# A change to a kernel

A Trainium2 kernel in raw Bass. Each change is traced through the code before it is run; then its result is given, and at the end why.

## The inputs

From the reference program:

~~~python
D_MODEL = 1024
BATCH = 1
SEQ = 256
DEPTH = 1
MOBA_HEADS = 8
HEAD_DIM = 64
MOBA_WIDTH = MOBA_HEADS * HEAD_DIM
MOBA_BLOCK = 256
MOBA_TOPK = 3
MOBA_Q_CHUNK = 32
ROPE_THETA = 500000.0
ROPE_DIM = HEAD_DIM // 4
RWKV_HEADS = 8
RWKV_WIDTH = RWKV_HEADS * HEAD_DIM
RWKV_DECAY_LORA = 64
RWKV_AAA_LORA = 64
RWKV_GATE_LORA = 128
RWKV_SHIFT_WIDTH = 3 * RWKV_WIDTH + RWKV_DECAY_LORA + RWKV_AAA_LORA + RWKV_GATE_LORA
GN_EPS = 64e-5
IN_SIZES = (MOBA_WIDTH, MOBA_WIDTH, MOBA_WIDTH, RWKV_SHIFT_WIDTH, 2 * D_MODEL)
IN_WIDTH = sum(IN_SIZES)
PEER_HEADS = 8
PEER_NKEYS = 128
PEER_EXPERTS = PEER_NKEYS * PEER_NKEYS
PEER_QDIM = 256
PEER_HALF = PEER_QDIM // 2
PEER_TOPK = 16
PEER_CHUNK = 128
RMS_EPS = 1e-6
NEG_INF = -1e30
DEPTH_2 = 2
N_A = DEPTH_2 // 2
N_B = DEPTH_2 - N_A
H_A = 4
DK_A = D_MODEL // H_A
DV_A = 2 * DK_A
WIDTH_A = H_A * DV_A
CHUNK = 128
ROPE_BASE_A = 10000.0
H_B = 16
QK_NOPE = 128
QK_ROPE = 64
V_HEAD = 128
Q_LORA = 768
KV_LORA = 512
Q_BLOCK = 128
def setup_inputs(seed=0):
    out = dict(first_inputs(seed))
    for name, value in second_inputs(seed + 1).items():
        if name != "x":
            out[name + "_2"] = value
    return out
def setup_inputs(seed=0):
    import zlib
    import numpy as np
    out = dict(_drawn_inputs(seed))
    spreads = {}
    factors = {'b_ada': 3.608,
     'norm1_g': 5.059,
     'q_norm_g': 8.0,
     'k_norm_g': 8.0,
     'rwkv_w2': 6.539,
     'rwkv_k_k': 7.695,
     'rwkv_k_a': 4.041,
     'rwkv_ln_g': 8.0,
     'rwkv_ln_b': 32.715,
     'norm2_g': 3.908,
     'b_q_norm_2': 8.0,
     'kv_norm_2': 8.0}
    for name, (base, spread) in spreads.items():
        noise = np.random.default_rng([zlib.crc32(name.encode()), seed]).standard_normal(out[name].shape)
        drawn = base * np.exp(spread * noise) if base else spread * noise
        out[name] = __import__('jax').numpy.asarray(drawn.astype(out[name].dtype))
    for name, factor in factors.items():
        out[name] = (out[name] * factor).astype(out[name].dtype)
    return out
~~~

## The kernel

This version passes the check below. Parts that the changes do not touch are left out, as marked.

~~~python
import concourse.bass as bass
from concourse import mybir
from concourse.alu_op_type import AluOpType as ALU
from contextlib import ExitStack
import numpy as np
F32 = mybir.dt.float32
F32R = mybir.dt.float32r
I32 = mybir.dt.int32
U32 = mybir.dt.uint32
ACT = mybir.ActivationFunctionType
AX = mybir.AxisListType
P = 128
T = 256
# ... lines 14 to 17 left out
for _n, _w in (("ones", 128), ("sel", 1), ("inv", 1), ("eps", 4), ("ident", 128), ("blk", 128), ("rotA", 128),
               ("rotB", 128), ("mXd", 128), ("mXo", 128), ("mYd", 128), ("m32s", 128), ("m32i", 128), ("mask3", 384),
               ("iota", 128), ("spread", 128)):
# ... lines 21 to 34 left out
WEIGHTS = {
    "ada": (8, 2, 8), "adr": (2, 8, 16), "in_wag": (8, 2, 1), "in_rkv": (8, 2, 6), "in_v": (8, 2, 2), "in_qk": (8, 2, 4),
    "in_g": (8, 2, 8), "pm": (4, 4, 2), "pr": (4, 4, 2), "wo": (8, 2, 4), "wq": (8, 2, 8), "sub": (1, 16, 1),
# ... lines 38 to 44 left out
FEW, MANY = 3, 6
PIECE = 2048
NS = 2
BASE = MANY * PIECE
PEER_BASE = FEW * PIECE
ARENA = 36200
# ... lines 51 to 58 left out
def front_order():
    dots = iter([x for j in range(16) for x in (("adr", j), None)])
    seq = []
    for u, x in enumerate(of_chunks("in_wag", (0,)) + of_chunks("in_rkv", KRV)):
        seq += [x] + [next(dots) for _ in range(ZDOTS[u])]
    units = of_chunks("in_v", range(2)) + [None]
    qk = iter(of_chunks("in_qk", range(4)))
    for _ in range(4):
        units += [None, next(qk)]
    units = iter(units + list(qk) + of_chunks("in_g", range(8)))
    seq += [next(units) for _ in range(5)]
    for d, u in zip(sum(DOTS, ()), sum(UNITS, ())):
        seq += [next(units) for _ in range(u)] + [next(dots) for _ in range(d)]
    seq += list(units)
    assert next(dots, 0) == 0
# ... lines 74 to 90 left out
    kt, nf, _ = WEIGHTS[CHUNKS[c][0]]
# ... lines 92 to 119 left out
def chunk_before(c):
    s = chunk_slot(c)
    return next((b for b in range(c - 1, -1, -1) if chunk_slot(b) == s), None)
# ... lines 123 to 135 left out
        self.at, self.bank, self.zero, self.dry = {}, {}, zero, True
    def on(self, name):
        if self.dry:
            return self.at.get(name, (self.zero, 1))
        return self.at[name]
class Lane:
    def __init__(self, q, sem, marks):
        self.q, self.sem, self.marks, self.n, self.met = q, sem, marks, 0, {}
    def wait_ge(self, sem, v):
        if v > self.met.get(sem.name, 0):
            self.met[sem.name] = v
            self.q.wait_ge(sem, v)
    def up(self, name=None):
        self.n += 1
        if name is not None:
            self.mark(name)
        return self.sem, 1
    def mark(self, name):
        self.marks.at[name] = (self.sem, self.n)
    def last(self):
        return self.sem, self.n
# ... lines 157 to 159 left out
    def take(self, n):
        o = self.at
        self.at += n
        assert self.at <= self.hi, (self.at, self.hi)
        return self.t[:, o:o + n]
# ... lines 165 to 168 left out
def bc(ap, n):
    return ap.unsqueeze(1).broadcast_to([P, n, T])
# ... lines 171 to 176 left out
class Mem:
    def __init__(self, nc, ctx, D, out):
# ... lines 179 to 183 left out
        self.ar, self.con, self.vec = sbuf("ar", [P, ARENA]), sbuf("con", [P, C1W]), sbuf("vec", [P, VECW])
# ... lines 185 to 190 left out
        self.pe_done, self.dve_done, self.act_done, self.pool_done = (
            sem(n) for n in ("pe_done", "dve_done", "act_done", "pool_done"))
        self.vec_load, self.x_load, self.con_load, self.lora_loads, self.c_load, self.table_loads, self.stored = (
            sem(n) for n in ("vec_load", "x_load", "con_load", "lora_loads", "c_load", "table_loads", "stored"))
        self.gate_stored, self.gate_loaded = ([sem(f"gate{i}_{n}") for i in range(k)] for n, k in (("stored", 2), ("loaded", 4)))
        self.far = nc.dram_tensor("far_gates", [P, 64 * T], F32, kind="Internal").ap()
# ... lines 197 to 202 left out
    def cst(self, name, lo=0, hi=None):
        o, w = C1[name]
        return self.con[:, o + lo:o + (w if hi is None else hi)]
    def vc(self, name, i=0, n=1):
        o, _ = VEC[name]
        return self.vec[:, o + i:o + i + n]
    def m4(self, name):
        return self.cst(name).unsqueeze(1).broadcast_to([P, 4, P])
    def tile(self, name):
        return self.ps[self.marks.bank.get(name, 0)][:, :]
    def chunk(self, c):
        s = chunk_slot(c)
        o = s * PIECE if c >= LATER or s < FEW else self.extra_at + (s - FEW) * PIECE
        return self.ar[:, o:o + chunk_size(c)]
    def loaded(self, c):
        return self.slot_loaded[chunk_slot(c)], 16 * ROUND[c]
    def front(self):
        ar = self.ar
        A = Arena(ar, FEW * PIECE, ARENA)
        self.cA, self.sA, self.tS = A.take(T), A.take(T), A.take(256).rearrange("p (q i) -> p q i", q=4)
        self.cwide = ar[:, A.at:A.at + 1024]
# ... lines 224 to 231 left out
        self.XN = ar[:, xn_at:xn_at + 2048].rearrange("p (k t) -> p k t", k=8)
        self.XM = ar[:, xn_at + 2048:xn_at + 4096].rearrange("p (k t) -> p k t", k=8)
# ... lines 234 to 240 left out
        R = Arena(ar, prep_at, A.at)
# ... lines 242 to 247 left out
        L = Arena(ar, lora_at, lora_at + 1536)
# ... lines 249 to 254 left out
        S = Arena(ar, places_at, A.at)
# ... lines 256 to 261 left out
        Q = Arena(ar, st_at, st_at + 2048)
# ... lines 263 to 265 left out
        self.sqH, self.rsH = ar[:, places_at:places_at + 2048].rearrange("p (k t) -> p k t", k=8), self.Ysq[:, 0, :]
        self.MIX = ar[:, prep_at:prep_at + 2048].rearrange("p (k t) -> p k t", k=8)
# ... lines 268 to 272 left out
    def peer(self):
        ar, RH, RL = self.ar, self.RH, self.RL
        third = 32 * T
        self.H = ar[:, PEER_BASE:PEER_BASE + 3 * third].rearrange("p (i t) -> p i t", t=T)
        at = PEER_BASE + 2 * third
        self.Qp = Arena(ar, at, ARENA).tiles(16)
        self.S = ar[:, at + 4096:at + 8192].rearrange("p (a g n) -> p a g n", a=2, g=16)
        M = Arena(ar, at, at + 4096)
        self.cand = M.take(2048).rearrange("p (h x) -> p h x", h=8)
        self.top = M.take(256).rearrange("p (g k) -> p g k", g=16)
        self.ti = M.take(256).bitcast(U32).rearrange("p (g k) -> p g k", g=16)
        self.tif = M.take(256).rearrange("p (h a k) -> p h a k", h=8, a=2)
        self.bs = M.take(128).rearrange("p (h k) -> p h k", h=8)
        self.bj = M.take(128).bitcast(U32).rearrange("p (h k) -> p h k", h=8)
        self.raw, self.fi = M.take(128).bitcast(U32), M.take(128)
        self.res = [[M.take(128) for _ in range(3)] for _ in range(2)]
        B = Arena(ar, PEER_BASE + 3 * third, ARENA)
# ... lines 290 to 297 stand in the diff
    def layer_a(self):
        B = Arena(self.ar, BASE, ARENA)
        K2B = B.take(512)
        self.keep = B.at
        K2 = B.take(2048)
        self.K2, self.K2B = K2, K2B
        self.cosA, self.sinA, self.dec = K2[:, 0:T], K2[:, T:2 * T], K2[:, 512:2048]
        self.cosB, self.sinB = K2B[:, 0:T], K2B[:, T:2 * T]
        self.QK = B.tiles(16)
        self.V2 = B.take(4096).rearrange("p (t f) -> p t f", t=2)
        self.Gs = B.tiles(16)
        self.tb = [B.tiles(4) for _ in range(2)]
        self.sgA = [B.tiles(2) for _ in range(2)]
        self.PT = [B.take(384) for _ in range(4)]
        self.meanA, self.rsdA = B.take(T), B.take(T)
        self.diag = [B.take(128) for _ in range(8)]
# ... lines 314 to 316 left out
    def layer_b(self):
        B = Arena(self.ar, self.keep, ARENA)
        self.kr, self.Kn = B.tiles(2), B.tiles(16)
        self.V3 = B.take(4096).rearrange("p (t f) -> p t f", t=2)
        self.Qr = B.tiles(8)
        at = B.at
        self.Qn = B.tiles(16)
        Bn = Arena(self.ar, at, B.at)
        self.lat, self.Ql, self.sq6 = Bn.tiles(4), Bn.tiles(6), Bn.tiles(6)
        self.rsdB, self.meanB = B.take(T), B.take(T)
        self.sr = B.tiles(2)
        self.sgB = [B.tiles(2) for _ in range(2)]
        self.att3 = [B.take(384) for _ in range(3)], [B.take(384) for _ in range(2)]
        self.GB = B.tiles(16)
        self.lnB = flat(self.V3)[:, 0:2048].rearrange("p (k t) -> p k t", k=8)
class Feed:
    def __init__(self, split):
        self.split, self.issued, self.taken, self.ni, self.nt = split, 0, 0, 0, 0
    def take(self):
        while self.issued < len(CHUNKS) and self.ni - self.nt < NS and self.issued - self.taken < FEW:
            name, j = CHUNKS[self.issued]
            if name not in RAW:
                if self.split is not None:
                    self.split(self.ni, name, j)
                self.ni += 1
            self.issued += 1
        n = self.nt
        if CHUNKS[self.taken][0] not in RAW:
            self.nt += 1
# ... lines 346 to 352 stand in the diff
    s = n % NS * PIECE
    src, h, l = (x.rearrange("p (k f) -> p k f", k=kt)
                 for x in (m.chunk(c), m.WH[:, s:s + kt * nf * P], m.WL[:, s:s + kt * nf * P]))
    half = max(kt // 2, 1)
    return c, src, h, l, ((0, half), (half, kt))
def half_over(n, i):
    def size(x):
        kt, nf, _ = WEIGHTS[SPLIT[x][0]]
        return kt * nf
    return i if size(n) == size(n - NS) else 1
# ... lines 363 to 366 left out
        for _ in range(2 * nf - 1):
# ... lines 368 to 376 left out
        for _ in range(3):
# ... lines 378 to 382 left out
def with_dots(steps, dots):
    for n in ZDOTS:
        next(steps)
# ... lines 386 to 390 left out
def some(steps, n=1):
    for _ in range(n):
        next(steps, None)
def finish(steps):
    for _ in steps:
        pass
def beside(main, side, ratio):
    due = 0.0
    for _ in main:
        due += ratio
        while due >= 1:
            due -= 1
            next(side, None)
def tensor_program(q, m):
    p = Lane(q, m.pe_done, m.marks)
    on, cst, small = m.marks.on, m.cst, m.small
    ident, ones, blk = cst("ident"), cst("ones"), cst("blk")
    RH, RL = m.RH, m.RL
    feed = Feed(None)
    ring, side = {"ids": list(range(7)), "at": 0}, {"ids": [5, 6], "at": 0}
    holder = {}
# ... lines 412 to 417 stand in the diff
    def bank(name, of=ring):
        b = of["ids"][of["at"] % len(of["ids"])]
        of["at"] = (of["at"] + 1) % len(of["ids"])
        return give(b, name)
    def mm(o, pairs, start=True, stop=True, skip=False):
        for i, (l, r) in enumerate(pairs):
            ins = q.matmul(o, l, r, start=start and i == 0, stop=stop and i == len(pairs) - 1, skip_group_check=skip)
        return ins
    def mm3(o, trip, start=True, stop=True, skip=False):
# ... lines 427 to 429 left out
        return mm(o, pairs, start, stop, skip)
    def take():
        n = feed.take()
        name, j = SPLIT[n]
        _, _, h, l, halves = split_views(m, n, name, j)
        return n, h, l, halves
# ... lines 436 to 484 left out
    def colsum(tile, x, nk, need):
        p.wait_ge(*on(need))
        mm(bank(tile)[:, 0:T], [(ones, x[:, k, :]) for k in range(nk)]).then_inc(*p.up(tile))
    def tile_sums(tag, f, last, sq, x=None):
# ... lines 489 to 492 left out
        if x is not None:
            mm(b[:, 0:T], [(ones, x[:, f, :])], start=f == 0, stop=f == last, skip=True)
        ins = mm(b[:, T:2 * T], [(ones, sq[:, f, :])], start=f == 0 and x is None, stop=f == last, skip=True)
        if f == last:
            ins.then_inc(*p.up((tag, "sums")))
    def blksum(tag, src, need):
        s2 = flat(src)
        for f in range(2):
            b = bank((tag, f))
            p.wait_ge(*on(need))
            mm(b, [(blk, s2[:, f * 512:(f + 1) * 512])]).then_inc(*p.up((tag, f)))
    def head_sums(o, src, ts, need):
        p.wait_ge(*on(need))
        for k in range(4):
            ins = mm(o[32 * k:32 * k + 32, 0:ts.stop - ts.start], [(blk[:, 0:P:4], src[:, k, ts])])
        return ins
    def spread(tag, rows, need):
        w = rows.shape[1]
        banks = [bank((tag, f)) for f in range(0, 4, 2)]
        p.wait_ge(*on(need))
        for g in range(2):
            if g == 1:
                p.wait_ge(*p.last())
            for f, o in zip(range(0, 4, 2), banks):
                s = slice(32 * (f + g), 32 * (f + g) + 32)
                mm(o[:, g * w:(g + 1) * w], [(cst("spread")[s, :], rows[s, :])]).then_inc(*p.up((tag, f)))
    def ada(j):
# ... lines 520 to 525 left out
        for k in range(8):
            s = slice(32 * (k % 4), 32 * (k % 4) + 32)
            ins = mm(b[s, 0:256], [(m.cw[:, k, :], w[:, k, :])], start=k < 4, stop=k >= 4)
        ins.then_inc(*p.up(("ada", j)))
    def ada_sum(j):
        p.wait_ge(*on(("out", ("ada", j))))
        b = bank(("ada sum", j))
        for f in range(2):
            ins = mm(b[:, f:f + 1], [(m.ada_rows[j % 2][:, f * P:(f + 1) * P], cst("sel"))])
        ins.then_inc(*p.up(("ada sum", j)))
    def attention(tag, heads, dv, parts, vof, base, pts, scs, need):
        def scores(h):
# ... lines 538 to 541 left out
            mm(b[:, 0:128], [(x[:, 0:128], k[:, 0:128]) for x, k in pr])
            mm(b[:, 128:384], [(x[:, 128:256], k[:, 0:256]) for x, k in pr]).then_inc(*p.up((tag, "sc", h)))
# ... lines 544 to 549 left out
        def values(h):
# ... lines 551 to 553 left out
            mm(b[o:o + dv, 0:256], [(vof(h, 0), pts[h % 2][:, 0:256])], stop=False)
            mm(b[o:o + dv, 128:256], [(vof(h, 1), pts[h % 2][:, 256:384])], start=False).then_inc(*p.up((tag, "va", h)))
# ... lines 556 to 574 left out
    def quads(tag, hf, ls, rs, *need):
# ... lines 576 to 580 left out
        for k in range(4):
            for i, g in enumerate(gs):
                ins = mm(b4(banks[i])[:, k, :], [(ls(g, k), rs(g, k))])
                if k == 3:
                    ins.then_inc(*p.up((tag, g)))
    def halves_of(tag, hf, w, ls, rs, need):
# ... lines 587 to 590 left out
        for k in range(4):
            for i, g in enumerate(gs):
                lo = 64 * (g % 2)
                ins = mm(banks[i][lo:lo + 64, k * w:(k + 1) * w], [(ls(g, k), rs(g, k))])
                if k == 3:
                    ins.then_inc(*p.up((tag, g)))
    def pair(hf):
# ... lines 598 to 625 left out
        quads("ar", hf, of(m.be), of(m.rd))
# ... lines 627 to 631 left out
        for g in gs:
            b = bank(("xv", g))
            p.wait_ge(*on(("out", ("yk", g))))
            for k in range(4):
                ins = mm(b[:, k * 64:k * 64 + 64], [(Yk(g, k), cols(vT, g, k))])
# ... lines 637 to 650 left out
        for g in gs:
# ... lines 652 to 654 left out
            for k in range(4):
                ins = mm(b[:, k * 64:k * 64 + 64], [(R(g, k), m.places[g % 2][1][:, k, :])])
# ... lines 657 to 659 left out
    def states():
        ST, U, WT = m.ST, m.U0, m.WT
        beT, kdT, vT = (m.turned[n] for n in ("be", "kd", "v"))
        for c in range(8):
            hf, rb = c // 4, 32 * (c % 4)
            cs = slice(c * 32, c * 32 + 32)
            def outer(bs, lhs, rhs, start):
                for k in range(4):
                    for par in range(2):
                        f = slice(k * P + 64 * par, k * P + 64 * par + 64)
                        ins = mm(bs[64 * par:64 * par + 64, k * 64:k * 64 + 64], [(lhs[rb:rb + 32, hf, f], rhs(par, k, f))],
# ... lines 671 to 676 left out
            for par in range(2):
# ... lines 678 to 681 left out
                for k in range(4):
                    ins = mm(b[rb:rb + 32, k * 64:k * 64 + 64], [(WT[lo:lo + 64, k, cs], ST[lo:lo + 64, c, k, :])])
                ins.then_inc(*p.up(("ws", c, par)))
            yield
            if c < 7:
                p.wait_ge(*on(("out", ("ws", c, 1))))
                outer(bs, beT, lambda par, k, f: U[rb:rb + 32, hf, par, k, :], False).then_inc(*p.up(("state mm", c)))
            if c % 4 == 3:
# ... lines 690 to 692 left out
                for g in gs:
                    p.wait_ge(*on(("out", ("ar", g))))
                for k in range(4):
                    for i, g in enumerate(gs):
                        lo = 64 * i
                        mm(banks[i][lo:lo + 64, k * P:(k + 1) * P], [(U[:, hf, i, k, :], m.AR[g][:, k, :])],
                           start=k == 0, stop=False, skip=True)
                for k in range(4):
                    for x in range(4):
                        for i, g in enumerate(gs):
# ... lines 703 to 705 left out
                            ins = mm(o, [(ST[lo:lo + 64, cx, k, :], m.rd[lo:lo + 64, k, cx * 32:cx * 32 + 32])],
# ... lines 707 to 710 left out
    def q_sums():
        b = bank("q sums")
        p.wait_ge(*on(("qk squared", 0)))
        for tt in range(2):
            for k in range(4):
                o = 8 * tt + 2 * k
                ins = mm(b[:, o:o + 2], [(m.squares[0][:, k, tt * P:(tt + 1) * P], blk[:, 0:P:64])])
        ins.then_inc(*p.up("q sums"))
    def partners(f):
# ... lines 720 to 723 left out
        mm(b, [(cst("rotA"), m.qk[:, f:f + 2, :])]).then_inc(*p.up(("rotA", f)))
    def y_sum(tag, hf, src, need):
        b = bank((tag, hf))
        p.wait_ge(*on(need))
        mm(b4(b), [(blk, src[:, :, hf * P:(hf + 1) * P])]).then_inc(*p.up((tag, hf)))
# ... lines 729 to 731 left out
    def front():
# ... lines 733 to 737 left out
        mm(bank(("norm1",))[:, 0:T], [(ones, m.rs)]).then_inc(*p.up(("norm1",)))
# ... lines 739 to 746 left out
        for hf in range(2):
            b = bank(("lora w", hf))
            p.wait_ge(*on("lora in"))
            mm(b, [(m.zl[0:64, 0, hf * P:(hf + 1) * P], m.lw[0:64, 0:512]), (cst("ones")[0:1, :], m.w0[0:1, :])]
               ).then_inc(*p.up(("lora w", hf)))
        for d, (lo, hi, z, off) in ((1, (64, 128, 0, 0)), (2, (0, 128, 1, 512))):
            for f in range(0, 4, 2):
                b = bank(("lora", d, f))
                for g in range(2):
                    ins = mm(b[:, g * T:(g + 1) * T], [(m.lw[lo:hi, off + (f + g) * P:off + (f + g + 1) * P], m.zl[lo:hi, z, :])])
                ins.then_inc(*p.up(("lora", d, f)))
        some(zs, 4)
        for nm, mask in (("sums", "m32i"), ("sums before", "m32s")):
            for f in range(0, 4, 2):
                b = bank((nm, f))
                p.wait_ge(*on(("out", ("lora w", 1))))
                for g in range(2):
                    for hf in range(2):
                        ins = mm(b[:, g * T + hf * P:g * T + (hf + 1) * P], [(m.LT[:, hf, (f + g) * P:(f + g + 1) * P], cst(mask))])
# ... lines 766 to 771 left out
        ring["ids"], ring["at"] = [0, 1, 2, 3, 4, 7], 0
# ... lines 773 to 783 left out
        at = attention("moba", 8, 64, lambda h: [(head(m.qk[:, 0:4, :], h), head(m.qk[:, 4:8, :], h))],
                       lambda h, kt: m.Vt[:, kt, 64 * h:64 * h + 64], lambda h: 64 * (h % 2), m.att1[1], m.att1[0],
                       ["qk ready"])
        for i, _ in enumerate(states()):
# ... lines 788 to 799 left out
        steps = proj_steps("pm", 8, "oms")
# ... lines 801 to 805 left out
        ring["ids"], ring["at"] = list(range(7)), 0
        proj("pr", 12, "ors")
        steps = proj_steps("wo", 0, by="mixs")
# ... lines 809 to 816 left out
    def beside_recurrence():
# ... lines 818 to 821 left out
        for nm, src in (("v", m.zv), ("al", m.al), ("be", m.be), ("kd", m.kd)):
            turn(nm, src, "rwkv in")
            yield
            next(qk)
            yield
        yield from qk
        yield from proj_steps("in_g", 0, of=side)
    def dot_chunks():
        for _ in range(16):
# ... lines 831 to 833 left out
    def up(b_):
        for r in range(16):
            n, h, l, halves = take()
            tile = ("up", b_, r)
            b = bank(tile)
            for i, (x, z) in enumerate(halves):
                p.wait_ge(*on(("lo", n, i)))
                for e in range(2):
                    fs = slice(e * P, (e + 1) * P)
                    ins = mm3(b[:, e * T:(e + 1) * T], [(h[:, k, fs], l[:, k, fs], RH[:, k, :], RL[:, k, :])
                                                        for k in range(x, z)], start=i == 0 and e == 0,
                              stop=i == 1 and e == 1, skip=True)
                    if e == 0:
                        yield
                ins.then_inc(*p.up(tile))
                p.mark(("used", n, i))
                yield
    def gate():
        for t in range(0, T, 4):
            b = bank(("gate", t)).rearrange("p (i t) -> p i t", t=4)
# ... lines 854 to 860 stand in the diff
    def down(b_):
        for r in range(16):
            n, h, l, _ = take()
            p.wait_ge(*on(("hidden lo", b_, r)))
            xh, xl = m.HG[r % 2]
            end = b_ == 3 and r == 15
            for e, tt in ((0, 0), (1, 0), (0, 1), (1, 1)) if end else ((0, 0), (0, 1), (1, 0), (1, 1)):
                p.wait_ge(*on(("lo", n, e)))
                ts = slice(tt * P, (tt + 1) * P)
                for dh in range(2):
# ... lines 871 to 879 left out
    def peer():
        proj("wq", 0, by="xs2")
        feed.take()
        p.wait_ge(*m.loaded(CHUNKS.index(("sub", 0))))
        p.wait_ge(*on(("out", ("wq", 14))))
        sub = m.chunk(CHUNKS.index(("sub", 0)))
        for tt in range(2):
            for g in range(0, 16, 4):
                tile = ("keys", tt, g)
                b = bank(tile)
                for k in range(4):
                    ins = mm(b[:, k * P:(k + 1) * P], [(m.Qp[:, g + k, tt * P:(tt + 1) * P], sub[:, (g + k) * P:(g + k + 1) * P])])
                ins.then_inc(*p.up(tile))
# ... lines 893 to 905 stand in the diff
        beside(up(3), g, 1)
        finish(g)
        finish(down(1))
        finish(up(2))
        finish(down(0))
        finish(down(2))
        finish(down(3))
        for i in range(4):
            holder[4 + i] = ("down", i)
        banks = [bank(("turn back", k)) for k in range(0, 8, 2)]
# ... lines 916 to 923 left out
        ring["ids"], ring["at"] = list(range(7)), 0
        barrier(2)
    def with_sums(name, tag, x, sq, k0, by):
        steps = proj_steps(name, k0, by=by)
# ... lines 928 to 933 left out
    def retention():
        proj("a_qk", 0, by="xs3")
        steps = tok_steps("a_v", 0)
        for h in range(4):
# ... lines 938 to 941 left out
            mm(b[:, 0:256], [(k[:, d, 0:128], x[:, d, :]) for d in range(2)])
            mm(b[:, 256:384], [(k[:, d, 128:256], x[:, d, 128:256]) for d in range(2)]).then_inc(*p.up(("ret", h)))
        finish(steps)
        steps = proj_steps("a_g", 0)
        for j in range(8):
            some(steps, 4)
            if j < 4:
# ... lines 949 to 951 left out
                for tt in range(2):
                    b = bank(("ret o", j, tt))
                    mm(b, [(w[:, tt * P:(tt + 1) * P], m.V2[:, 0, c])] + [(w[:, 256:384], m.V2[:, 1, c])] * tt
                       ).then_inc(*p.up(("ret o", j, tt)))
            elif j >= 5:
                for h in (0, 1) if j == 5 else (j - 4,):
                    for f in range(0, 4, 2):
# ... lines 959 to 961 left out
                        for g in range(2):
                            for tt in range(2):
                                o = g * T + tt * P
                                ins = mm(b[:, o:o + P], [(m.oT[h][:, tt, (f + g) * P:(f + g + 1) * P], m.diag[2 * h + tt])])
# ... lines 966 to 969 left out
    def rotB(tag, x, need):
# ... lines 971 to 973 left out
        mm(b[:, 0:n * T], [(cst("rotB"), x)]).then_inc(*p.up((tag, "rot")))
    def mla():
# ... lines 976 to 985 left out
        steps = proj_steps("uqr", 8, by="qls")
# ... lines 987 to 993 left out
        ring["ids"], ring["at"] = list(range(5)), 0
# ... lines 995 to 998 left out
        for _ in attention("mla", 16, 128, parts, lambda h, kt: m.V3[:, kt, h * P:(h + 1) * P], lambda h: 0, m.att3[1],
                           m.att3[0], ["qr roped"]):
            some(fill)
        finish(fill)
        ring["ids"], ring["at"] = list(range(7)), 0
# ... lines 1004 to 1009 left out
def scalar_program(q, m):
    a = Lane(q, m.act_done, m.marks)
    on, cst, vc, small, tile = m.marks.on, m.cst, m.vc, m.small, m.tile
    RH, RL = m.RH, m.RL
    def AC(o, x, f, name=None, apart=False, **k):
        if not apart:
            a.wait_ge(*a.last())
# ... lines 1017 to 1051 left out
    def root(o, need, x, n, eps, name):
        a.wait_ge(*on(need))
        AC(o, x, ACT.Sqrt, name, scale=1.0 / n, bias=cst("eps", eps, eps + 1))
# ... lines 1055 to 1094 left out
    def front():
# ... lines 1096 to 1115 left out
        for _ in range(7):
# ... lines 1117 to 1172 left out
        for hf in range(2):
            for i, _ in enumerate(zip(group(2 * hf), group(2 * hf + 1))):
# ... lines 1175 to 1180 left out
                if (hf, i) == (0, 6):
                    a.wait_ge(*on("angle cos"))
                    AC(m.cA, m.cA, ACT.Sin, "rope ready")
# ... lines 1184 to 1186 left out
                if (hf, i) == (1, 0):
                    a.wait_ge(*on("q sums"))
                    AC(m.q_rms, tile("q sums")[:, 0:16], ACT.Sqrt, ("out", "q sums"), bias=cst("eps", 3, 4))
                    for f in range(2):
                        t = ("k norm", f)
                        a.wait_ge(*on(t))
                        AC(half_of(m.k_root, 2 * f), tile(t), ACT.Sqrt, ("out", t), scale=1.0 / 64, bias=cst("eps", 0, 1))
# ... lines 1194 to 1209 left out
        AC(small[:, 48:49], cst("eps", 0, 1), ACT.Sqrt)
        steps = walk("pm", feed)
# ... lines 1212 to 1215 left out
        steps = walk("pr", feed)
# ... lines 1217 to 1229 left out
    def y_root(hf):
        t = ("y var", hf)
        a.wait_ge(*on(t))
        AC(m.Yrt[hf], tile(t)[:, 0:P], ACT.Sqrt, ("out", t), scale=1.0 / 64, bias=cst("eps", 1, 2))
# ... lines 1234 to 1238 left out
    def beside_recurrence():
# ... lines 1240 to 1248 left out
        for nm in ("v", "al", "be", "kd"):
            if nm == "v":
                a.wait_ge(*on("bonus ready"))
# ... lines 1252 to 1254 left out
            next(qk)
            yield
        yield from qk
        def half_tanh(t, f, n):
            a.wait_ge(*on(t))
            a.wait_ge(*on(("yk", 3) if f < 4 else ("ar", 3) if f < 8 else ("wt", 3)))
            q.activation((m.Gm if f < 8 else m.Gr)[:, f % 8:f % 8 + n, :], pairs(tile(t)), ACT.Tanh,
                         scale=0.5).then_inc(*a.up(("out", t)))
        yield from walk("in_g", feed, half_tanh)
    def dot_chunks():
        for _ in range(16):
# ... lines 1266 to 1294 left out
        yield
        yield
        copy(m.WT[lo:lo + 64, :, ts], ("wt", g), b4(tile(("wt", g)))[lo:lo + 64, :, :])
        yield
    def up(b_):
        for r in range(16):
            feed.take()
            yield
            yield
            yield
# ... lines 1305 to 1311 stand in the diff
            q.activation(m.H[:, i0:i0 + 2, :], tile(t).rearrange("p (n t) -> p n t", n=2),
                         ACT.Gelu).then_inc(*a.up(("out", t)))
            yield
    def down(b_, before=None):
        def pair(r):
            a.wait_ge(*on(("gated", b_ // 2)))
            if r >= 2:
                a.wait_ge(*on(("down", b_, r - 2)))
            elif before is not None:
                a.wait_ge(*on(("down", before, 14 + r)))
# ... lines 1322 to 1332 left out
    def far_gates():
        for t in range(0, T, 4):
            s, o = t // 8 % 2, t // 4 % 2 * T
            b = ("gate", t)
# ... lines 1337 to 1339 left out
            AC(m.gate_out[s][:, o:o + T], tile(b)[:, T:2 * T], ACT.Copy, ("far gate", t))
            if o > 0:
                a.wait_ge(*a.last())
                q.dma_start(m.far[:, 64 * (t - 4):64 * (t + 4)], m.gate_out[s]).then_inc(m.gate_stored[s], 16)
# ... lines 1344 to 1358 left out
    def peer():
# ... lines 1360 to 1367 left out
        beside(up(0), r, 0.25)
        beside(up(1), r, 0.25)
        finish(r)
        g = far_gates()
        beside(up(3), g, 1)
# ... lines 1373 to 1385 left out
    def retention():
# ... lines 1387 to 1403 left out
        steps = walk("a_g", feed, silu)
        for j in range(8):
# ... lines 1406 to 1413 left out
            if j == 3:
                a.wait_ge(*a.last())
# ... lines 1416 to 1428 left out
    def layer_norm(l, sq, mean, rsd):
        tag = ("ln", l)
        AC(small[:, 48:49], cst("eps", 0, 1), ACT.Sqrt)
# ... lines 1432 to 1434 left out
    def mla():
# ... lines 1436 to 1447 left out
        def gate(t, f, n):
# ... lines 1449 to 1456 left out
        steps = walk("b_q4", feed, with_squares(m.Ql, "ql", 0, (("lat", "ms"))))
# ... lines 1458 to 1465 left out
        finish(walk("b_g", feed, gate, (0,)))
        proj("uqr", copies(m.Qr))
        finish(walk("uqn", feed, copies(m.Qn), (0,)))
        fill = chain(walk("uqn", feed, copies(m.Qn), range(1, 8)), walk("b_g", feed, gate, range(1, 8)))
# ... lines 1470 to 1474 left out
        for i, _ in enumerate(at):
# ... lines 1476 to 1491 left out
def vector_program(q, m):
    v = Lane(q, m.dve_done, m.marks)
    on, cst, vc, small, mod, tile = m.marks.on, m.cst, m.vc, m.small, m.mod, m.tile
    RH, RL = m.RH, m.RL
    def TT(o, x, y, op, name=None):
        v.wait_ge(*v.last())
        q.tensor_tensor(o, x, y, op).then_inc(*v.up(name))
    def TS(o, x, s1, s2, op0, op1, name=None):
        v.wait_ge(*v.last())
# ... lines 1501 to 1504 left out
    def STT(o, x, s, y, op0, op1, name=None):
        v.wait_ge(*v.last())
        q.scalar_tensor_tensor(o, x, s, y, op0, op1).then_inc(*v.up(name))
    def CP(o, x, name=None):
        v.wait_ge(*v.last())
        q.tensor_copy(o, x).then_inc(*v.up(name))
    def REC(o, x, name=None):
        v.wait_ge(*v.last())
# ... lines 1513 to 1536 left out
    def scaled(tag, dst, x, scale, rsd, k0, k1):
        v.wait_ge(*v.last())
# ... lines 1539 to 1549 left out
    def attention(tag, heads, scaled_scores, scs):
        def scores(h):
# ... lines 1552 to 1559 left out
            v.wait_ge(*v.last())
            q.reduce_max(n[:, 0:1], s[:, 0:128], AX.X, negate=True).then_inc(*v.up())
            q.reduce_max(n[:, 1:2], s[:, 128:384], AX.X, negate=True).then_inc(*v.up((tag, "max", h)))
        def weights(h):
# ... lines 1564 to 1567 left out
            v.wait_ge(*v.last())
# ... lines 1569 to 1582 left out
    def front():
# ... lines 1584 to 1588 left out
        CP(m.cw, small[:, 0:8].unsqueeze(2).broadcast_to([P, 8, 32]), "c wide")
# ... lines 1590 to 1610 left out
        for _ in range(7):
            feed.take()
        v.wait_ge(*v.last())
# ... lines 1614 to 1637 left out
        def keyed(x):
            v.wait_ge(*v.last())
# ... lines 1640 to 1666 left out
        v.wait_ge(*v.last())
# ... lines 1668 to 1683 left out
        for i, _ in enumerate(states()):
# ... lines 1685 to 1708 left out
        v.wait_ge(*on(("out", ("in_g", 14))))
        steps = walk("pm", feed, first)
# ... lines 1711 to 1715 left out
        steps = walk("pr", feed, second)
# ... lines 1717 to 1737 left out
    def angles():
# ... lines 1739 to 1741 left out
        TS(cA, cA, cst("inv"), None, ALU.mult, None)
# ... lines 1743 to 1750 left out
    def beside_recurrence():
        yield from walk_tok("in_v", feed)
        for f in range(0, 4, 2):
# ... lines 1754 to 1756 left out
            q.tensor_tensor(m.Aa[:, f:f + 2, :], pairs(tile(t)), m.zv[:, f:f + 2, :], ALU.mult).then_inc(*v.up("bonus ready"))
# ... lines 1758 to 1760 left out
        for _ in range(4):
            yield
            next(qk)
            yield
        yield from qk
        yield from walk("in_g", feed)
# ... lines 1767 to 1778 left out
    def queries(i):
# ... lines 1780 to 1788 left out
        if 6 <= i < 10:
# ... lines 1790 to 1792 left out
            v.wait_ge(*on("rope ready"))
# ... lines 1794 to 1796 left out
            TT(o, o, r, ALU.add, "qk ready")
    def scaled_scores(h, s, b):
        for tt, (x, z) in enumerate(((0, 128), (128, 384))):
            STT(s[:, x:z], b[:, x:z], m.q_rms[:, 8 * tt + h:8 * tt + h + 1], cst("mask3", x, z), ALU.mult, ALU.add)
# ... lines 1801 to 1805 left out
    def y_scaled(hf):
# ... lines 1807 to 1811 left out
        v.wait_ge(*v.last())
# ... lines 1813 to 1821 left out
    def group(g):
# ... lines 1823 to 1843 left out
        masked(m.AR[g], ("ar", g), "m32i")
# ... lines 1845 to 1856 left out
    def states():
        ST, U, Yy = m.ST, m.U0, m.Yy
        v.wait_ge(*v.last())
        q.memset(ST[:, 0, :, :], 0.0).then_inc(*v.up(("state", 0)))
        tS = m.tS
        for c in range(8):
# ... lines 1863 to 1870 left out
            if c < 7:
                v.wait_ge(*on(("state mm", c)))
                TT(tS, tile(("state", c))[:, 0:256].rearrange("p (q i) -> p q i", q=4), ST[:, c, :, :], ALU.add,
                   ("out", ("state", c)))
                TT(ST[:, c + 1, :, :], tS, m.state_decay[:, :, c:c + 1].broadcast_to([P, 4, 64]), ALU.mult, ("state", c + 1))
            if c % 4 == 3:
                for g in (2 * hf, 2 * hf + 1):
                    lo, ts = 64 * (g % 2), slice(hf * P, hf * P + P)
                    t = ("y", g)
                    v.wait_ge(*on(t))
                    TT(Yy[lo:lo + 64, :, ts], b4(tile(t))[lo:lo + 64, :, :], Yy[lo:lo + 64, :, ts], ALU.add, ("out", t))
            yield
    def up(b_):
        for _ in range(16):
            feed.take()
            yield
# ... lines 1887 to 1918 stand in the diff
            yield
    def far_gated():
        for t in range(0, T, 8):
            k = t // 16
            hv = m.H[:, 32:96, t:t + 8].rearrange("p i (b t) -> p i b t", b=2)
            v.wait_ge(m.gate_loaded[k % 4], 16 * (k // 4 + 1))
            v.wait_ge(*on(("out", ("up", 2, 15))))
            q.tensor_tensor(hv, hv, m.gate_in[k % 4][:, 64 * (t % 16):64 * (t % 16) + 512].rearrange("p (b i t) -> p i b t", b=2, t=4),
                            ALU.mult).then_inc(*v.up(("gated", 1, t)))
# ... lines 1928 to 1944 left out
    def top16(rows):
        n = len(rows)
        for r in range(2):
            s8 = slice(8 * r, 8 * r + 8)
            for i, (src, vals, idx) in enumerate(rows):
                v.wait_ge(v.sem, v.n - n + 1 if r else v.n - i)
                q.max(vals[:, s8], src).then_inc(*v.up())
            for i, (src, vals, idx) in enumerate(rows):
                v.wait_ge(v.sem, v.n - n + 1)
                q.max_index(idx[:, s8], vals[:, s8], src).then_inc(*v.up())
            if r == 0:
                for i, (src, vals, idx) in enumerate(rows):
                    v.wait_ge(v.sem, v.n - n + 1)
                    q.match_replace(src, vals[:, s8], src, -3.0e38).then_inc(*v.up())
    def routing():
        S, top, ti, tif, cand, bs, bj = m.S, m.top, m.ti, m.tif, m.cand, m.bs, m.bj
        for tt in range(2):
# ... lines 1962 to 1966 left out
            for h in range(0, 8, 4):
                v.wait_ge(*v.last())
                q.tensor_tensor(cand[:, h:h + 4, :].rearrange("p h (a b) -> p h a b", a=16),
                                tv[:, h:h + 4, 0, :].unsqueeze(3).broadcast_to([P, 4, 16, 16]),
                                tv[:, h:h + 4, 1, :].unsqueeze(2).broadcast_to([P, 4, 16, 16]), ALU.add).then_inc(*v.up())
                v.wait_ge(*v.last())
# ... lines 1973 to 1975 left out
            TT(gf, bs, bs[:, :, 0:1].broadcast_to([P, 8, 16]), ALU.subtract, ("best", tt))
# ... lines 1977 to 1979 left out
            TT(gf, gf, small[:, 40:48].unsqueeze(2).broadcast_to([P, 8, 16]), ALU.mult)
# ... lines 1981 to 1984 left out
            for a in range(2):
                v.wait_ge(*v.last())
# ... lines 1987 to 1991 left out
                TT(o3, m.fi.unsqueeze(2).broadcast_to([P, 128, 16]),
                   cst("iota", 0, 16).unsqueeze(1).broadcast_to([P, 128, 16]), ALU.is_equal)
                yield
                v.wait_ge(*v.last())
                o4 = oh.rearrange("p (h x k) -> p h x k", h=8, k=16)
                q.tensor_tensor(o4, o4, tif[:, :, a, :].unsqueeze(2).broadcast_to([P, 8, 16, 16]), ALU.mult).then_inc(*v.up())
                yield
                v.wait_ge(*v.last())
                q.reduce_sum(m.res[tt][a], o3, AX.X).then_inc(*v.up("routed"))
                yield
    def peer():
        proj("wq")
        feed.take()
# ... lines 2005 to 2018 stand in the diff
        finish(down(1))
        finish(up(2))
        g = far_gated()
        beside(down(0), g, 0.5)
        finish(g)
        finish(down(2))
        finish(down(3))
        for tt in range(2):
            v.wait_ge(*on(("down tokens", tt)))
# ... lines 2028 to 2065 left out
    def retention():
# ... lines 2067 to 2081 left out
        steps = walk_tok("a_v", feed)
        for h in range(4):
# ... lines 2084 to 2090 left out
            v.wait_ge(*v.last())
# ... lines 2092 to 2095 left out
        steps = walk("a_g", feed, silu)
# ... lines 2097 to 2108 left out
        for j in range(8):
            some(steps, 4)
            if j == 3:
                v.wait_ge(*on("o roots"))
                REC(m.o_squares, m.o_squares)
                v.wait_ge(*v.last())
                for h in range(4):
                    for tt in range(2):
                        i = 2 * h + tt
                        q.tensor_scalar(m.diag[i], cst("ident"), m.o_squares[:, i:i + 1], None,
# ... lines 2119 to 2134 left out
    def rms(tag, x, nk, gname):
        v.wait_ge(*on((tag, "root")))
        REC(m.rsdB, m.rsdB)
        v.wait_ge(*v.last())
# ... lines 2139 to 2148 left out
    def mla():
# ... lines 2150 to 2153 left out
        steps = walk("b_q4", feed)
# ... lines 2155 to 2162 left out
        def gate(t, f, n):
            v.wait_ge(*on(("tanh b", f)))
            STT(m.GB[:, f:f + 2, :], m.sgB[f // 2 % 2], 1.0, pairs(tile(t)), ALU.add, ALU.mult, ("out", t))
        finish(walk("b_g", feed, gate, (0,)))
        steps = walk("uqr", feed)
# ... lines 2168 to 2174 left out
        fill = chain(walk("uqn", feed, None, range(1, 8)), walk("b_g", feed, gate, range(1, 8)))
# ... lines 2176 to 2179 left out
        def scaled_scores(h, s, b):
            STT(s, b[:, 0:384], float(192.0 ** -0.5), cst("mask3"), ALU.mult, ALU.add)
# ... lines 2182 to 2186 left out
        for i, _ in enumerate(attention("mla", 16, scaled_scores, m.att3[0])):
# ... lines 2188 to 2203 left out
def gpsimd_program(q, m):
    g = Lane(q, m.pool_done, m.marks)
    on, cst, small = m.marks.on, m.cst, m.small
# ... lines 2207 to 2228 left out
def sync_program(q, m):
    s = Lane(q, m.stored, m.marks)
    on = m.marks.on
    q.dma_start(m.Xt[:, :], m.D["xT"]).then_inc(m.x_load, 16)
    for c in dma_order():
        name, j = CHUNKS[c]
        before = chunk_before(c)
# ... lines 2236 to 2252 left out
        if c == CHUNKS.index(("u", 32)):
            s.wait_ge(*on(("gate", T - 4)))
            for x in range(2):
                s.wait_ge(m.gate_stored[x], 16 * (T // 16))
        for k in range(4) if (name, j) == ("u", 32) else range(j, j + 1) if name == "v" and 4 <= j < 16 else ():
            if k >= 4:
                s.wait_ge(*on(("gated", 1, 16 * (k - 4) + 8)))
            q.dma_start(m.gate_in[k % 4], m.far[:, 1024 * k:1024 * k + 1024]).then_inc(m.gate_loaded[k % 4], 16)
# ... lines 2261 to 2302 left out
def constants():
# ... lines 2304 to 2332 left out
    put("iota", col * np.ones((P, 1)))
# ... lines 2334 to 2362 left out
def lay_weights(i):
# ... lines 2364 to 2379 left out
    W["in_g"] = tile(win[:, 3328:5376], 2)
# ... lines 2381 to 2395 left out
    up = i["kv_w_up_2"].reshape(512, 16, 256)
# ... lines 2397 to 2424 left out
def lay_inputs(inputs):
# ... lines 2426 to 2433 left out
    m["cwide"] = np.broadcast_to(i["c"], (P, 1024))
    m["pos"] = np.ascontiguousarray(np.broadcast_to(i["positions"], (P, T)))
# ... lines 2436 to 2448 left out
~~~

## The check

Each version is built for the chip and then run in the instruction-level simulator with its race detector on. The run must end, and the outputs must be finite and agree with the reference within bounds. A version can fail by a data race, a semaphore race, a deadlock, NaN or inf, wrong values, a read of memory that it has not written, or a refusal by the build. The simulator fills memory that was never written with NaN and refuses most reads of bytes that still belong to an earlier tile. The race detector takes semaphore waits and drains, with what follows from them, as order. Queue order serves between TensorE's matmuls and transposes, except in the row-tile case below; on another engine it does not order a compute instruction's write after an earlier compute instruction's read, whatever the distance. It also counts as data races, when nothing orders them, two engines on one PSUM bank and 32-partition quadrant, reads included; two matmuls from different row tiles of one tiling mode into one bank and quadrant; and two Pool instructions in which different Q7 cores both read or both write the same 16 partitions, the cores being counted from each operand's start partition. A wait on an engine's compute instruction covers its earlier compute instructions. Most reads of SBUF or PSUM bytes last written under another tensor's name are refused, padding included.

## Change 1, to the kernel above

~~~diff
--- before.py
+++ after.py
@@ -290,8 +290,10 @@
         self.ids = B.take(3 * T).rearrange("p (a t) -> p a t", a=3)
         at = B.at
         self.rows_j = [B.take(P * 8).rearrange("p (t j) -> p t j", t=8) for _ in range(2)]
-        self.rows_i = [B.take(P * 4).rearrange("p (t i) -> p t i", t=4) for _ in range(2)]
+        self.rows_i = [B.take(P * 4).rearrange("p (t i) -> p t i", t=4) for _ in range(3)]
         self.gate_out = [B.take(512) for _ in range(2)]
+        early = ar[:, PEER_BASE + 2 * third:PEER_BASE + 3 * third].rearrange("p (r a t i) -> p r a t i", r=16, a=2, t=2)
+        self.early_j, self.early_i = early[:, :, 0, :, :], early[:, :, 1, :, :]
         self.gate_in = [ar[:, at + 1024 * k:at + 1024 * k + 1024] for k in range(4)]
         self.HG = [(RH[:, 8 + 2 * i:10 + 2 * i, :], RL[:, 8 + 2 * i:10 + 2 * i, :]) for i in range(2)]
         self.ot = ar[:, PEER_BASE + third + 2048:PEER_BASE + third + 4096].rearrange("p (t d) -> p t d", t=2)
@@ -346,7 +348,7 @@
         self.taken += 1
         return n
 def low_on_gpsimd(name, j):
-    return name == "in_g" or name == "u" and j < 32 and j % 4 != 3
+    return name == "in_g" or name == "u" and j < 28 and j % 4 != 3
 def split_views(m, n, name, j):
     kt, nf, _ = WEIGHTS[name]
     c = CHUNKS.index((name, j))
@@ -412,6 +414,8 @@
     def give(b, name):
         if b in holder:
             p.wait_ge(*on(("out", holder[b])))
+            if holder[b][0] == "gate":
+                p.wait_ge(*on(("far gate", holder[b][1])))
         holder[b] = name
         m.marks.bank[name] = b
         return m.ps[b][:, :]
@@ -854,7 +858,11 @@
             p.wait_ge(*on(("rows j", t // 8 * 8)))
             p.wait_ge(*on(("rows i", t)))
             for j in range(4):
-                ins = mm(b[:, :, j], [(m.rows_j[t // 8 % 2][:, t % 8 + j, :], m.rows_i[t // 4 % 2][:, j, :])])
+                if t % 16 + j < 2:
+                    l, r = m.early_j[:, t // 16, j, :], m.early_i[:, t // 16, j, :]
+                else:
+                    l, r = m.rows_j[t // 8 % 2][:, t % 8 + j, :], m.rows_i[t // 4 % 3][:, j, :]
+                ins = mm(b[:, :, j], [(l, r)])
             ins.then_inc(*p.up(("gate", t)))
             yield
     acc = [m.ps[4 + i][:, :] for i in range(4)]
@@ -893,13 +901,15 @@
         p.mark("sub used")
         ring["ids"], ring["at"] = [0, 1, 2, 3], 0
         finish(up(0))
-        finish(up(1))
+        steps = up(1)
+        some(steps, 48)
         for tt in range(2):
             b = bank(("ids", tt))
             p.wait_ge(*on("routed"))
             for i in range(3):
                 ins = q.transpose(b[:, i * P:(i + 1) * P], m.res[tt][i], ident)
             ins.then_inc(*p.up(("ids", tt)))
+        finish(steps)
         for i in range(4):
             p.wait_ge(*on(("out", holder[4 + i])))
         g = gate()
@@ -1305,7 +1315,7 @@
             t = ("up", b_, r)
             a.wait_ge(*on(t))
             if b_ == 3:
-                a.wait_ge(*on("ids ready"))
+                a.wait_ge(*on(("gate", 16 * r)))
             elif b_ == 2:
                 a.wait_ge(*on(("hidden lo", 1, r)))
             i0 = 32 * PLACE[b_] + 2 * r
@@ -1887,32 +1897,43 @@
             yield
             yield
             yield
+    def row_i(o, t):
+        return q.tensor_scalar(o, cst("iota"), m.ids[:, 0, t:t + 1], m.ids[:, 2, t:t + 1], ALU.is_equal, ALU.mult)
+    def early_rows():
+        for r in range(0, 16, 4):
+            j = m.ids[:, 1, 16 * r:16 * r + 64].rearrange("p (r t) -> p r t", r=4)[:, :, 0:2]
+            q.tensor_tensor(m.early_j[:, r:r + 4, :, :], cst("iota").unsqueeze(1).unsqueeze(1).broadcast_to([P, 4, 2, P]),
+                            j.unsqueeze(3).broadcast_to([P, 4, 2, P]), ALU.is_equal).then_inc(*v.up())
+            yield
+            for x in range(r, r + 4):
+                for t in range(2):
+                    row_i(m.early_i[:, x, t, :], 16 * x + t).then_inc(*v.up())
+                yield
     def gate():
         def rows_j(t):
+            o = 2 if t % 16 == 0 else 0
             if t >= 16:
                 v.wait_ge(*on(("gate", t - 12)))
-            v.wait_ge(*on("ids ready"))
-            q.tensor_tensor(m.rows_j[t // 8 % 2], cst("iota").unsqueeze(1).broadcast_to([P, 8, P]),
-                            m.ids[:, 1, t:t + 8].unsqueeze(2).broadcast_to([P, 8, P]),
+            q.tensor_tensor(m.rows_j[t // 8 % 2][:, o:8, :], cst("iota").unsqueeze(1).broadcast_to([P, 8 - o, P]),
+                            m.ids[:, 1, t + o:t + 8].unsqueeze(2).broadcast_to([P, 8 - o, P]),
                             ALU.is_equal).then_inc(*v.up(("rows j", t)))
         def rows_i(t):
-            if t >= 8:
-                v.wait_ge(*on(("gate", t - 8)))
-            v.wait_ge(*on("ids ready"))
-            for x in range(4):
-                q.tensor_scalar(m.rows_i[t // 4 % 2][:, x, :], cst("iota"), m.ids[:, 0, t + x:t + x + 1],
-                                m.ids[:, 2, t + x:t + x + 1], ALU.is_equal, ALU.mult).then_inc(*v.up(("rows i", t)))
-        rows_j(0)
-        rows_i(0)
+            if t >= 12:
+                v.wait_ge(*on(("gate", t - 12)))
+            for x in range(2 if t % 16 == 0 else 0, 4):
+                row_i(m.rows_i[t // 4 % 3][:, x, :], t + x).then_inc(*v.up(("rows i", t)))
+        def rows(t):
+            if t % 8 == 0:
+                rows_j(t)
+            rows_i(t)
+        rows(0)
+        rows(4)
         for t in range(0, T, 4):
-            n = t + 4
-            if n < T:
-                if n % 8 == 0:
-                    rows_j(n)
-                rows_i(n)
+            if t + 8 < T:
+                rows(t + 8)
             hv = m.H[:, 0:64, t:t + 4]
             b = ("gate", t)
-            v.wait_ge(*on(("far gate", t)))
+            v.wait_ge(*on(b))
             v.wait_ge(*on(("out", ("up", 1, 15))))
             q.tensor_tensor(hv, hv, tile(b)[:, 0:T].rearrange("p (i t) -> p i t", t=4), ALU.mult).then_inc(*v.up(("gated", 0)))
             v.mark(("out", b))
@@ -2005,14 +2026,18 @@
         v.wait_ge(*on(("out", ("keys", 1, 12))))
         r = routing()
         beside(up(0), r, 0.25)
-        beside(up(1), r, 0.25)
+        steps = up(1)
+        beside((next(steps) for _ in range(48)), r, 0.25)
         finish(r)
         for tt in range(2):
             t = ("ids", tt)
             ts = slice(tt * P, (tt + 1) * P)
             v.wait_ge(*on(t))
             CP(m.ids[:, :, ts], tile(t)[:, 0:384].rearrange("p (a t) -> p a t", a=3), ("out", t))
-        v.mark("ids ready")
+        v.wait_ge(*v.last())
+        early = early_rows()
+        beside(steps, early, 1.25)
+        finish(early)
         g = gate()
         beside(up(3), g, 1)
         finish(g)
~~~

### Trace

1. The diff, in order.
- Memory: `rows_i` grows from 2 to 3 slots of 512 columns; `early_j` and `early_i` are views of the last third of `H`; `gate_out` moves up.
- `low_on_gpsimd`: `u` 28, 29 and 30 leave Pool.
- `give`: reusing a gate bank now also waits for `("far gate", t)`.
- Tensor `gate`: tokens 16r and 16r+1 read the early views; the `rows_i` index is modulo 3.
- Tensor `peer`: the `ids` transposes move after 48 steps of `up(1)`.
- Scalar `up(3)`: the wait on `ids ready` becomes one on `("gate", 16 * r)`.
- Vector: `early_rows` is new, `gate` runs two groups ahead, and the wait before the product changes from `("far gate", t)` to `("gate", t)`.
- Vector `peer`: ids are copied at step 48, then the early rows run beside the rest of `up(1)`.

2. Space. `PEER_BASE` is 3*2048 = 6144 and `third` is 8192, so B starts at 30720. `ids` ends at 31488, `rows_j` at 33536, three `rows_i` at 35072, `gate_out` at 36096. The limit is 36200 columns, so 104 columns (416 bytes) remain. `gate_in[3]` covers 34560 to 35584, now over `rows_i[2]` and `gate_out[0]`. The sync queue waits for `("gate", T - 4)` and for both `gate_stored` counts of 16*16 before the first load, which covers the last PE read of the rows and the last store. This closes.

3. Early views. The range is 22528 to 30720, 16*2*2*128 = 8192 columns; block r holds 512. `Qp`, `S` and `M` lay there. Are their readers done? Routing is finished, the Vector engine has waited for `("ids", tt)`, which follows the transposes of `m.res`, and `v.wait_ge(*v.last())` covers the copies and earlier Vector accesses. The key matmuls came earlier on the PE, whose matmuls complete in program order. ScalarE's part of routing lies in omitted lines, but routing's later Vector steps use its exponential before `routed`. No fault is visible.

4. Operands of the early comparison. Output `[P,4,2,128]`; the ids slice of 64 viewed as r=4, t=16, cut to 2, gives `[P,4,2]`, broadcast to 128. That is three free dimensions, matching the Trainium skill's VectorE scalar-operand page, which describes tensor_tensor as three 3-D patterns. Every SBUF input starts at partition 0. `row_i` is the old instruction with new addresses. Legal.

5. Coverage of tokens. At t=0, PE reads early tokens 0 and 1, then `rows_j[0][:, 2]` and `[:, 3]`, and `rows_i[0]` slots 2 and 3; the writers start at 2. At t=8, `t % 16` is 8, so everything is normal. At t=240, block 15 is read. `early_rows` has 4*(1+4) = 20 yields against 16*1.25 = 20 advances, and `finish(early)` follows. PE's wait on `("rows i", t)` covers the earlier early writes on the Vector queue.

6. Slot reuse. `rows_i(12)` goes to slot 0 and waits for gate 0; `rows_i(16)` to slot 1 waits for gate 4; `rows_i(252)` to slot 0 waits for gate 240, the previous user. `rows_j(16)` replaces the slot used by gates 0 and 4 and waits for 4. `rows_j(248)` waits for gate 236, the last reader of slot 1. All match.

7. Overwriting by `up(3)`. If `PLACE[3]` is 2 (the table is omitted), tile r covers exactly early block r. ScalarE waits for gate 16r, the only reader of that block. PE issues gate 16r after main step 4r, while the up tile completes at step 4r+3, so the wait is satisfiable.

8. Could the moved transposes deadlock? PE completes tiles 0 to 11 of `up(1)`, then waits for `routed`. Vector's `finish(r)` is placed at the same step. ScalarE still issues its routing steps at a ratio of 0.25 over all of `up(1)`, and blocks at tile 12 after 64+48+3 steps, that is 28 advances. Is its last exponential within 28 advances? The generator is left out, so the count cannot be formed. In the printed Vector generator `("best", 1)` precedes all of the second half's `a` loop, which makes an earlier place plausible. It remains a small open risk.

9. Weight splits. At take 11 of `up(1)`, the lookahead of two issues `u` 28, so its Vector low half precedes the ids wait. `u` 29 comes at the next take, and its slot user `u` 27 has already been consumed by PE. `u` 28, 29 and 30 take the path of `u` 31. No cycle is seen.

10. Ring during `up(3)`. The ids are `[0, 1, 2, 3]`. With up tile 0 in bank a, gates 0, 4 and 8 fill b, c and d, and gate 12 takes a after the Gelu of tile 0. That Gelu needs gate 0 only, and the far gates before it are issued. Up tile 1 takes b and waits for `("out", ("gate", 0))` and, by the new lines in `give`, `("far gate", 0)`. The write against both readers is ordered.

11. The two readers against each other. PE fills one bank per gate tile: `"p (i t) -> p i t", t=4` covers 128*4 = 512 fp32 columns, 2 KiB. ScalarE reads `tile(b)[:, T:2 * T]` in `AC(..., ACT.Copy, ("far gate", t))`. Vector reads `tile(b)[:, 0:T]` in the product. Same bank, all four quadrants, different columns. The old Vector line `v.wait_ge(*on(("far gate", t)))` put the product after the copy. The new line is `v.wait_ge(*on(b))` with `b = ("gate", t)`, a PE mark.

12. Does anything else order them? For t=0 the Vector engine waits in `rows(8)` for nothing (8 < 12), then for gate 0, then for `("out", ("up", 1, 15))`, a ScalarE mark that precedes the far gates. For t=4, `rows(12)` waits for gate 0 only. For t=100, `rows(108)` waits for gate 96; gate 96's own bank wait concerns older tiles and says nothing of far gate 100.

13. In the other direction, might ScalarE wait for the product in the three omitted lines of `far_gates`? They are unchanged. Before the change the product at t waited for `("far gate", t)`, so such a wait would have been a cycle in a version that passes. ScalarE therefore does not wait for the product of the same t, and neither reader is ordered after the other.

14. The Trainium skill's PSUM page says ScalarE and VectorE reads of one bank and quadrant at once raise `PSUM_COLLISION`, even for disjoint columns, with wrong data read. The check counts two engines on one bank and quadrant as a race, reads included. The waits in `give` protect only the next PE write, not this pair.

15. Weighing. The pair of reads is unordered from t=0 on for all 64 gate tiles, whatever the schedule. The deadlock of step 8 rests on an unseen count and looks unlikely. Space, early rows and slot reuse hold. The forecast is a data race on the gate's PSUM bank between the ScalarE far copy and the Vector product.

Verdict before the run: it fails with a data race (chance of passing: 4 in 100).

### Result

The version failed with a data race.

~~~text
PsumBankConflict: PSUM bank conflict (core 0): Activation READ(ps3) and the earlier DVE READ(ps3) both use PSUM bank 3, partitions 0-31, and nothing orders them: the earlier instruction is DVE instruction #751 and engine Activation is only synchronized with DVE instructions through #741.
Prior Instruction I-4432 : DVE TensorTensor wait:S[pe_done]>=350 out=[dt.float32@ar_set+6144:[[36200, 128], [256, 64], [1, 4]]] in=[dt.float32@ar_set+6144:[[36200, 128], [256, 64], [1, 4]], dt.float32@ps3_set:[[512, 128], [1, 256]]] op=AluOpType.mult  update:S[dve_done]++1
Current Instruction I-1394 : ACT Activation wait:S[act_done]>=383 out=[dt.float32@ar_set+35072:[[36200, 128], [1, 256]]] in=[dt.float32@ps3_set+256:[[512, 128], [1, 256]], 0, 1, 0] func=ActivationFunctionType.Copy  update:S[act_done]++1
~~~

## Trying a fix

Steps 11 to 14 found it: DVE #751 is the product at t=0 (`H` at 6144), waiting only for `pe_done`, while Activation copies columns 256 onward of `ps3` to `gate_out[0]` at 35072. The product needs its `("far gate", t)` wait back.

~~~diff
--- before.py
+++ after.py
@@ -1934,5 +1934,5 @@
             hv = m.H[:, 0:64, t:t + 4]
             b = ("gate", t)
-            v.wait_ge(*on(b))
+            v.wait_ge(*on(("far gate", t)))
             v.wait_ge(*on(("out", ("up", 1, 15))))
             q.tensor_tensor(hv, hv, tile(b)[:, 0:T].rearrange("p (i t) -> p i t", t=4), ALU.mult).then_inc(*v.up(("gated", 0)))
~~~

The far copy follows gate t on PE, so the restored wait orders the product after both the matmuls and the other reader. No cycle appears: far gate t is issued before any Gelu whose bank needs product t, and `rows(t + 8)` still precedes product t. Early rows, three slots and the lookahead remain, with the space total unchanged. The remaining risk is a second fault hidden behind this one, such as a left-out reader of the early region. Chance of passing: 88 in 100.

The patched version passed the check.

The run confirms that ordering the product after the copy clears the reported race; the patched version was not run on a chip. The patch cures the fault and gives up the change's unordered product and copy, making the added wait in `give` redundant. The copy could instead wait for the product; that order was not run. The message prints only a `pe_done` wait on the product. The code also has `v.wait_ge(*on(("out", ("up", 1, 15))))`, a ScalarE mark, but that mark precedes the far copies and so does not order this pair.

## Why change 1 failed

The deciding rule is on the Trainium skill's PSUM page and in the check: two engines may not be on one bank and quadrant at once, reads and disjoint columns included. Before the change, the product's wait for the ScalarE copy ordered the pair. By that page, overlapping reads on a chip raise `PSUM_COLLISION` and mostly return wrong data.

The trace in hindsight. The forecast of a data race was right. Steps 11 to 13 decided it and hold. Step 13 argued over left-out lines of `far_gates`; the message confirms it for t=0, while step 15's "all 64 gate tiles" goes beyond the one pair reported. Step 7 assumed the omitted `PLACE`, step 3 left ScalarE's routing reads to omitted lines, and step 8 left a deadlock open. The patched version keeps that code and passes, which settles those doubts for the simulator only.

To carry over. When a wait between ScalarE and VectorE readers of one PSUM bank and quadrant is replaced by a wait on the PE producer, check that the two reads are still ordered, even for disjoint columns; a wait placed before the bank's next writer does not order them.
